# A change to a kernel

A Trainium2 kernel in Tile for eight cores. Each change is traced through the code before it is run; then its result is given, and at the end why.

## The inputs

From the reference program:

~~~python
D_MODEL = 2048
BATCH = 1
SEQ = 512
DEPTH = 1
HEAD_DIM = 128
N_HEADS = D_MODEL // HEAD_DIM
N_HEADS_A = N_HEADS // 2
N_HEADS_B = N_HEADS - N_HEADS_A
WIDTH_A = N_HEADS_A * HEAD_DIM
WIDTH_B = N_HEADS_B * HEAD_DIM
DIL_CONFIGS = ((128, 1), (512, 4), (2048, 16))
DIL_BLOCK = 128
NSA_KV_GROUPS = 2
NSA_HPG = N_HEADS_B // NSA_KV_GROUPS
KV_WIDTH_B = NSA_KV_GROUPS * HEAD_DIM
CMP_BLOCK = 32
CMP_STRIDE = 16
CMP_HIDDEN = 2 * HEAD_DIM
SEL_BLOCK = 64
SEL_TOP_N = 16
SEL_FORCED_LOCAL = 2
SEL_Q_CHUNK = 64
FORCE_BONUS = 1.0e3
WIN_SIZE = 512
WIN_BLOCK = 128
N_GATES = 3
FFN_HIDDEN = -(-(8 * D_MODEL) // (3 * 256)) * 256
RMS_EPS = 1e-6
NEG_INF = -1e30
COL_SIZES = (WIDTH_A, WIDTH_A, WIDTH_A,
             WIDTH_B,
             KV_WIDTH_B, KV_WIDTH_B,
             KV_WIDTH_B, KV_WIDTH_B,
             KV_WIDTH_B, KV_WIDTH_B,
             N_HEADS_B * N_GATES)
P_IN = sum(COL_SIZES)
kernel_name = "hybrid_dilated_nsa_swiglu_block"
def setup_float32(seed: int = 0) -> dict:
    key = jax.random.key(0)
    ks = jax.random.split(key, 20)
    f32 = jnp.float32
    nrm = lambda k, shape, fan_in: jax.random.normal(k, shape, f32) * (fan_in ** -0.5)
    gain = lambda k, shape: 1.0 + 0.02 * jax.random.normal(k, shape, f32)
    return {
        "x": jax.random.normal(ks[0], (BATCH, SEQ, D_MODEL), f32),
        "norm1_g": gain(ks[1], (DEPTH, D_MODEL)),
        "w_in": nrm(ks[2], (DEPTH, D_MODEL, P_IN), D_MODEL),
        "cmp_pe_k": 0.1 * jax.random.normal(ks[3], (DEPTH, CMP_BLOCK, HEAD_DIM), f32),
        "cmp_w1_k": nrm(ks[4], (DEPTH, CMP_BLOCK * HEAD_DIM, CMP_HIDDEN), CMP_BLOCK * HEAD_DIM),
        "cmp_w2_k": nrm(ks[5], (DEPTH, CMP_HIDDEN, HEAD_DIM), CMP_HIDDEN),
        "cmp_pe_v": 0.1 * jax.random.normal(ks[6], (DEPTH, CMP_BLOCK, HEAD_DIM), f32),
        "cmp_w1_v": nrm(ks[7], (DEPTH, CMP_BLOCK * HEAD_DIM, CMP_HIDDEN), CMP_BLOCK * HEAD_DIM),
        "cmp_w2_v": nrm(ks[8], (DEPTH, CMP_HIDDEN, HEAD_DIM), CMP_HIDDEN),
        "grp_norm_a": gain(ks[9], (DEPTH, WIDTH_A)),
        "grp_norm_b": gain(ks[10], (DEPTH, WIDTH_B)),
        "w_out": nrm(ks[11], (DEPTH, WIDTH_A + WIDTH_B, D_MODEL), WIDTH_A + WIDTH_B),
        "norm2_g": gain(ks[12], (DEPTH, D_MODEL)),
        "w_gate": nrm(ks[13], (DEPTH, D_MODEL, FFN_HIDDEN), D_MODEL),
        "w_up": nrm(ks[14], (DEPTH, D_MODEL, FFN_HIDDEN), D_MODEL),
        "w_down": nrm(ks[15], (DEPTH, FFN_HIDDEN, D_MODEL), FFN_HIDDEN),
        "final_g": gain(ks[16], (D_MODEL,)),
    }
def setup_float32(seed=0):
    import zlib
    import numpy as np
    out = dict(_drawn_inputs(seed))
    spreads = {}
    factors = {'norm1_g': 2.71,
     'cmp_pe_k': 8.0,
     'grp_norm_a': 15.389,
     'grp_norm_b': 15.802,
     'norm2_g': 5.2,
     'final_g': 8.433,
     'cmp_pe_v': 3.109}
    for name, (base, spread) in spreads.items():
        noise = np.random.default_rng([zlib.crc32(name.encode()), seed]).standard_normal(out[name].shape)
        drawn = base * np.exp(spread * noise) if base else spread * noise
        out[name] = __import__('jax').numpy.asarray(drawn.astype(out[name].dtype))
    for name, factor in factors.items():
        out[name] = (out[name] * factor).astype(out[name].dtype)
    return out
def setup_inputs():
    return {k: jnp.asarray(v).astype(jnp.bfloat16) for k, v in setup_float32(0).items()}
~~~

## The kernel

This version passes the check below. Parts that the changes do not touch are left out, as marked.

~~~python
import numpy as np
import concourse.bass as bass
from concourse import mybir
from concourse.libnrt import (
    PhysicalAddress,
    get_dma_mask_from_physical,
    logical_to_physical_core_id,
)
BF = mybir.dt.bfloat16
F32 = mybir.dt.float32
ACTF = mybir.ActivationFunctionType
ALU = mybir.AluOpType
AX = mybir.AxisListType
S, D, HD = 512, 2048, 128
FF = 5632
FC = FF // 8
# ... lines 17 to 31 left out
def _tables():
# ... lines 33 to 38 left out
    mult = ((d >= 0) & (d <= 128)).astype(int) + ((d >= 0) & (d % 4 == 0)) + ((d >= 0) & (d % 16 == 0))
    lnm = np.where(mult > 0, np.log(np.maximum(mult, 1)), 0.0)
    t = np.arange(512).reshape(4, 128).T[:, :, None]
# ... lines 42 to 44 left out
    for r in range(8):
        out[r, :, 0:512] = np.where(mult > 0, -sa[r] * d + lnm, NEG)
        out[r, :, 512:1024] = np.where(d >= 0, -sb[r] * d, NEG)
        out[r, :, 1024:] = np.where(rel >= 0, -sb[r] * rel, NEG).reshape(128, 124)
    return out
def _group_plan(node_parity):
    phys_of = [logical_to_physical_core_id(lg, node_parity, trn_type="TRN2") for lg in range(NODE)]
    progs = {}
    for lg, ps in enumerate(phys_of):
        first = lg - lg % 4
        taken, writes = 0, []
        for pd in phys_of[first : first + 4]:
            free = get_dma_mask_from_physical(ps, pd) & ~taken
            mine = [e for e in range(16) if free >> e & 1][:4]
            assert len(mine) == 4
            eng = sum(1 << e for e in mine)
            taken |= eng
            writes.append((pd, eng))
        progs[ps] = (lg % 8, writes)
    return progs
def _group_send(tc, cc, sem, pieces_of_rank):
    plans = {}
    for arm in tc.SwitchCoreId([mybir.EngineType.Pool], n=4 * NODE):
        par = arm.node_id_4 & 1
        if par not in plans:
            plans[par] = _group_plan(par)
        rank, writes = plans[par][arm.pa.phys]
        trs = []
        for pd, eng in writes:
            pa = PhysicalAddress.from_phys(pd)
            pieces = [
                ([src], [bass.Dst(dst, rid=pa.rid, pnc=pa.pnc, write_sem=sem.sem)])
                for src, dst in pieces_of_rank(rank)
            ]
            trs.append(bass.RemoteDMATransfer(dma_engine_mask=eng, pieces=pieces))
        cc.remote_dma_fused(trs)
def kernel(tc, ins, outs):
    nc = tc.nc
    out = outs[0]
    pid = nc.partition_id()
    r4 = pid % 4
    G8 = [list(range(8))]
    v, s, g, te = nc.vector, nc.scalar, nc.gpsimd, nc.tensor
    tabs_d = nc.inline_tensor(_tables(), "biastabs")
    ident_d = nc.inline_tensor(np.eye(128, dtype=np.float32), "ident32")
    bo = np.kron(np.eye(16), np.ones((8, 8))).astype(np.float32)
    sel8_d = nc.inline_tensor(np.tile(np.eye(8, dtype=np.float32), (1, 16)), "sel8")
    blk_d = nc.inline_tensor(bo, "blockones")
    with (
        tc.sbuf_pool(name="cst", bufs=1) as cst,
        tc.sbuf_pool(name="ovl", bufs=1) as ovl,
        tc.sbuf_pool(name="wk", bufs=3) as wk,
        tc.sbuf_pool(name="wp", bufs=8) as wp,
        tc.psum_pool(name="pmm", bufs=2) as pmm,
        tc.psum_pool(name="psc", bufs=2) as psc,
        tc.psum_pool(name="ptp", bufs=2) as ptp,
        tc.psum_pool(name="pac", bufs=2) as pac,
    ):
        T = lambda name, shape, dt=BF: cst.tile(shape, dt, name=name)
        O = lambda name, shape, off, dt=BF: ovl.tile(shape, dt, name=name, offset=off)
        xt = [O(f"xt{i}", [128, D], 40960 + 4096 * i) for i in range(4)]
        ident = T("ident", [128, 128], F32)
        identb = T("identb", [128, 128])
        ones32 = T("ones32", [128, 128], F32)
        vec1, vecs = T("vec1", [16, 128]), T("vecs", [128, 128])
        wd = O("wd", [128, 16, 512], 0)
        wt = O("wt", [128, 16, 196], 16384)
        tabs = T("tabs", [128, 1148], F32)
# ... lines 113 to 119 stand in the diff
        gf8 = O("gf8", [8, 256], 63488)
        sel8 = O("sel8", [8, 128], 64000, F32)
        sel8b = O("sel8b", [8, 128], 64512)
        blk = T("blk", [128, 128], F32)
        x2 = ins["x"][0]
        w_in = ins["w_in"][0].rearrange("(k p) c -> p k c", p=128)
        sy = nc.sync
        flow = []
        def ld(dst, src, depth=3):
            inst = sy.dma_start(out=dst, in_=src)
            if len(flow) >= depth:
                tc.add_manual_dep(
                    inst.ins,
                    flow[-depth].ins.name,
                    mybir.DependencyInfo(mybir.DependencyClass.Sync, mybir.DependencyReason.DATA),
                    reason="bounded prefetch queue",
                )
            flow.append(inst)
        def wcol(dst, off, n):
            ld(dst, w_in[:, :, bass.ds(off, n)])
        ld(xt[0][:], x2[0:128, :])
# ... lines 141 to 147 stand in the diff
        s.dma_start(out=vecs[32:64, :], in_=ins["cmp_pe_k"][0])
        s.dma_start(out=vecs[64:96, :], in_=ins["cmp_pe_v"][0])
        hi3 = (r4 + 1) // 4
        g128 = (pid // 4) * 128
        r2 = r4 // 2
        wcol(wd[:, :, 0:128], r4 * 256 + hi3 * 256 + g128 + 4096, 128)
# ... lines 154 to 179 stand in the diff
        ld(sel8[:], sel8_d[:, :], 2)
        wdv = ins["w_down"][0]
        for j in range(5):
            ld(wdn[:, j, :], wdv[128 * j : 128 * j + 128, :], 2)
        ld(wdn[0:64, 5, :], wdv[640:704, :], 2)
        v.tensor_copy(identb[:], ident[:])
        v.memset(ones32[:], 1.0)
        mhalf = T("mhalf", [128, 8], F32)
        v.memset(mhalf[:], -0.5)
        onesb = T("onesb", [128, 4])
        v.memset(onesb[:], 0.0)
        v.memset(onesb[:, 0:1], 1.0)
        v.memset(onesb[:, 3:4], 1.0)
        vps = ptp.tile([128, 1024], BF, tag="tp")
        te.transpose(vps[:, 0:16], vec1[:], identb[0:16, 0:16])
        g1c = T("g1c", [128, 16], F32)
        v.tensor_copy(g1c[:], vps[:, 0:16])
# ... lines 197 to 211 stand in the diff
                return sems.pop(0)
            def bcast(dst, src, **kw):
                sem = take()
                n = cc.remote_dma_broadcast_einops(dst, src, remote_sem=sem, **kw)
                cc.wait_inc(sem, n, acquire=[dst])
            def rsqrt_cols(dst, src, mul, n):
                tmp = wk.tile([128, 8], F32, tag="rsq")
                v.tensor_scalar(tmp[:, 0:n], src, mul, EPS, op0=ALU.mult, op1=ALU.add)
                g.tensor_tensor(dst, tmp[:, 0:n], mhalf[:, 0:n], op=ALU.pow)
            def bcast_cols(dst, cols, n):
                ps = ptp.tile([128, 512], F32, tag="tp")
                for i in range(n):
                    dg = wk.tile([128, 128], F32, tag="dg32")
                    v.tensor_scalar(dg[:], ident[:], cols[:, i : i + 1], None, op0=ALU.mult)
                    te.matmul(ps[:, 128 * i : 128 * i + 128], ones32[:], dg[:], start=True, stop=True)
                v.tensor_copy(dst, ps[:, 0 : 128 * n])
            xT = O("xT", [128, 16, S], 24576)
            ssq = T("ssq", [128, 4], F32)
            rstd = T("rstd", [128, 4], F32)
            rbc = T("rbc", [128, S], F32)
            junk = O("junk", [128, D], 65536)
            junk2 = T("junk2", [128, 256])
            kvT = T("kvT", [128, S])
            kaT, qaT, qbT = T("kaT", [128, S]), T("qaT", [128, S]), T("qbT", [128, S])
            vA = T("vA", [128, 4, 128])
            vsw = T("vsw", [128, 4, 64])
            gates = T("gates", [128, 4, 3], F32)
            def in_norm(h):
                for i in (2 * h, 2 * h + 1):
                    s.activation(junk[:], xt[i][:], ACTF.Square, accum_out=ssq[:, i : i + 1])
                    for q in range(2):
                        ps = ptp.tile([128, 8, 128], BF, tag="tp")
                        for j in range(8):
                            k = 8 * q + j
                            te.transpose(ps[:, j, :], xt[i][:, 128 * k : 128 * k + 128], identb[:])
                        v.tensor_tensor(
                            xT[:, 8 * q : 8 * q + 8, 128 * i : 128 * i + 128],
                            ps[:],
# ... lines 250 to 262 stand in the diff
                    v.scalar_tensor_tensor(dst[:, hs], ps[:, 0:256], scl, rbc[:, hs], op0=ALU.mult, op1=ALU.mult)
            def tok(h):
                for i in (2 * h, 2 * h + 1):
                    ps = pmm.tile([128, 512], F32, tag="mm")
                    for k in range(16):
                        te.matmul(ps[:, 0:67], xT[:, k, 128 * i : 128 * i + 128], wt[:, k, 128:195], start=k == 0, stop=k == 15)
                    rc = rstd[:, i : i + 1]
                    s.activation(vsw[:, i, :], ps[:, 0:64], ACTF.Copy, scale=rc)
                    gx = wk.tile([128, 3], F32, tag="gx")
                    v.tensor_scalar(gx[:], ps[:, 64:67], rc, 0.5, op0=ALU.mult, op1=ALU.mult)
                    gt = wk.tile([128, 3], F32, tag="gt")
                    s.activation(gt[:], gx[:], ACTF.Tanh)
                    v.tensor_scalar(gates[:, i, :], gt[:], 0.5, 0.5, op0=ALU.mult, op1=ALU.add)
            def va(h):
                ps = pmm.tile([128, 512], F32, tag="mm")
                for ii in range(2):
                    i = 2 * h + ii
                    for k in range(16):
# ... lines 281 to 349 stand in the diff
                v.tensor_tensor_reduce(sb[:, 0:n], sps, tab, -1.0, 1e20 if floor else 3e38, ALU.add, ALU.min, nm[:])
                pb = wk.tile([128, 512], BF, tag="pb")
                rs = wk.tile([128, 1], F32, tag="rs")
                s.activation(pb[:, 0:n], sb[:, 0:n], ACTF.Exp, bias=nm[:], scale=-1.0, accum_out=rs[:])
                if floor:
                    v.tensor_scalar(rs[:], rs[:], 1e-30, None, op0=ALU.max)
                ri = wk.tile([128, 1], F32, tag="ri")
                v.reciprocal(ri[:], rs[:])
                dg = wk.tile([128, 128], BF, tag="dgb")
                if gate is None:
                    v.tensor_scalar(dg[:], identb[:], ri[:], None, op0=ALU.mult)
# ... lines 361 to 404 stand in the diff
                            mm.append((vt[:, kb, :], ptb[:, 128 * kb : 128 * kb + 128]))
                for j, (l, r) in enumerate(mm):
                    te.matmul(o, l, r, start=j == 0, stop=j == len(mm) - 1)
                kind, i = sts[0][0:2]
                h, a = i // 2, 0 if kind == "A" else 1
                cs = slice(128 * (i % 2), 128 * (i % 2) + 128)
                s.activation(osq[h][a][:, cs], o, ACTF.Square)
                v.tensor_scalar(osend[h][a][:, cs], o, vc[:, 2 + a : 3 + a], None, op0=ALU.mult)
            hres = O("hres", [128, 4, 256], 65536, F32)
            osend = [[O(f"osend{h}{a}", [128, 256], 52224 + 1024 * h + 512 * a) for a in range(2)] for h in range(2)]
            sssend = [[T(f"sssend{h}{a}", [1, 256]) for a in range(2)] for h in range(2)]
            hsend = [O(f"hsend{h}", [128, 2, 256], 54272 + 1024 * h) for h in range(2)]
            s2send = [T(f"s2send{h}", [128, 2], F32) for h in range(2)]
            osq = [[O(f"osq{h}{a}", [128, 256], 56320 + 512 * a) for a in range(2)] for h in range(2)]
            def send_o(h, a):
                ps = pac.tile([128, 512], F32, tag="acc")
                te.matmul(ps[0:1, 0:256], onesb[:, 0:1], osq[h][a][:], start=True, stop=True)
                s.copy(sssend[h][a][:], ps[0:1, 0:256])
                bcast(oall[h][a][:], osend[h][a][:], repeat="R p f -> S p R f")
                bcast(ssall[h][a][:], sssend[h][a][:], repeat="R a f -> S (R a) f")
            def out_part(h, a):
                pss = psc.tile([128, 512], F32, tag="sc")
                for ii in range(2):
                    cs = slice(128 * ii, 128 * ii + 128)
                    te.matmul(pss[:, ii : ii + 1], ssall[h][a][:, cs], onesb[0:8, 0:1], start=True, stop=True)
                ro = wk.tile([128, 2], F32, tag="ro")
                rsqrt_cols(ro[:], pss[:, 0:2], 1.0 / 1024, 2)
                ps = pmm.tile([128, 512], F32, tag="mm")
                for ii in range(2):
                    i = 2 * h + ii
                    cs = slice(128 * ii, 128 * ii + 128)
# ... lines 436 to 441 stand in the diff
                for ii in range(2):
                    i = 2 * h + ii
                    cs = slice(128 * ii, 128 * ii + 128)
                    hh_ = hres[:, i, :]
                    hb = wk.tile([128, 256], BF, tag="hb")
                    v.tensor_copy(hb[:], hh_)
                    s.activation(junk2[:], hh_, ACTF.Square, accum_out=s2send[h][:, ii : ii + 1])
                    pt = ptp.tile([128, 1024], BF, tag="tp")
                    for j in range(2):
                        te.transpose(pt[:, 128 * j : 128 * j + 128], hb[:, 128 * j : 128 * j + 128], identb[:])
                        v.tensor_scalar(hsend[h][:, j, cs], pt[:, 128 * j : 128 * j + 128], vc[:, j : j + 1], None, op0=ALU.mult)
                bcast(hall[h][:].rearrange("p (r a) f -> p r a f", a=2), hsend[h][:], repeat="R p a f -> S p R a f")
                bcast(s2all[h][:], s2send[h][:], repeat="R p a -> S p R a")
            actT = O("actT", [128, 6, S], 57344)
            def ffn_half(h):
                hs = slice(256 * h, 256 * h + 256)
                s2 = wk.tile([128, 2], F32, tag="s2")
                v.tensor_reduce(s2[:], s2all[h][:].rearrange("p r a -> p a r"), axis=AX.X, op=ALU.add)
                r2 = wk.tile([128, 2], F32, tag="r2")
# ... lines 461 to 470 stand in the diff
                    v.tensor_tensor(gg[0:n, :], pg[0:n, 0:256], rb[0:n, :], op=ALU.mult)
                    sg = wk.tile([128, 256], F32, tag="pb", name="sg")
                    s.activation(sg[0:n, :], gg[0:n, :], ACTF.Tanh, scale=0.5)
                    v.scalar_tensor_tensor(gg[0:n, :], sg[0:n, :], 1.0, gg[0:n, :], op0=ALU.add, op1=ALU.mult)
                    return gg
                def act_of(gg, pu, j, n):
                    uu = wp.tile([128, 256], F32, tag="ptb", name="uu")
# ... lines 478 to 487 stand in the diff
                if 0 in cs:
                    pbs[i] = O(f"pbuf{i}", [128, D], 24576 + 4096 * i)
                pb = pbs[i]
                for c in cs:
                    ps = pmm.tile([128, 512], F32, tag="mm")
                    for k in range(6):
                        kk = 128 if k < 5 else 64
                        te.matmul(
                            ps[:], actT[0:kk, k, 128 * i : 128 * i + 128], wdn[0:kk, k, 512 * c : 512 * c + 512],
                            start=k == 0, stop=k == 5,
                        )
                    if c % 2:
                        s.copy(pb[:, 512 * c : 512 * c + 512], ps[:])
                    else:
                        v.tensor_copy(pb[:, 512 * c : 512 * c + 512], ps[:])
            def down_send(i):
                pb = pbs[i]
                own = pb[:, bass.ds(pid * 256, 256)]
                v.tensor_tensor(own, own, hres[:, i, :], op=ALU.add)
                bcast(prec[i][:], pb[:], rearrange="R (S p) (f n) -> S (p f) R n", sizes={"S": 8, "p": 16, "f": 8})
            def fin_sum(i):
                ps = psc.tile([128, 512], F32, tag="sc")
                for r in range(8):
                    te.matmul(ps[:, 0:256], identb[:], prec[i][:, r, :], start=r == 0, stop=r == 7)
                sq = wk.tile([128, 1], F32, tag="sq")
                s.activation(junk2[:], ps[:, 0:256], ACTF.Square, accum_out=sq[:])
                return ps, sq
            def fin_out(i, ps, sq):
                p1 = pac.tile([128, 512], F32, tag="acc")
                te.matmul(p1[:, 0:1], blk[:], sq[:], start=True, stop=True)
                rf = wk.tile([128, 1], F32, tag="rf")
                rsqrt_cols(rf[:], p1[:, 0:1], 1.0 / D, 1)
                fs = O(f"fs{i}", [128, 256], 52224 + 512 * i)
                v.scalar_tensor_tensor(fs[:], ps[:, 0:256], rf[:], gf[:], op0=ALU.mult, op1=ALU.mult)
                bcast(fall[i], fs[:], repeat="R p n -> S p R n")
                ov = out[0, 128 * i : 128 * i + 128, :].rearrange("(r t) (f n) -> t f r n", t=16, f=8)
                sy.dma_start(out=ov, in_=fall[i])
            pbs = {}
            def final_gain():
                v.tensor_copy(sel8b[:], sel8[:])
                gps = ptp.tile([128, 512], F32, tag="tp")
                te.matmul(gps[:, 0:256], sel8b[:], gf8[:], start=True, stop=True)
# ... lines 530 to 599 stand in the diff
                ffn_half(0)
                ffn_half(1)
                final_gain()
                down_cols(0, (0, 1, 2, 3))
                down_send(0)
                for i in range(1, 4):
                    down_cols(i, (0, 1, 2))
                    st = fin_sum(i - 1)
                    down_cols(i, (3,))
                    fin_out(i - 1, *st)
                    down_send(i)
                fin_out(3, *fin_sum(3))
~~~

## The check

Each version is built for the chip and then run in the instruction-level simulator with its race detector on. The run must end, and the outputs must be finite and agree with the reference within bounds. A version can fail by a data race, a semaphore race, a deadlock, NaN or inf, wrong values, a read of memory that it has not written, or a refusal by the build. The simulator fills memory that was never written with NaN and refuses most reads of bytes that still belong to an earlier tile. Tile gives a tile its slot at its first write; tiles of one tag take their slots in the order in which the code first writes them, while other ready work may be reordered; a deadlock over slots is found when the kernel is built.

## Change 1, to the kernel above

~~~diff
--- before.py
+++ after.py
@@ -113,7 +113,8 @@
         w1k, w1v = O("w1k", [128, 8, 256], 57344), O("w1v", [128, 8, 256], 61440)
         w2k, w2v = T("w2k", [128, 2, 128]), T("w2v", [128, 2, 128])
         wo = T("wo", [128, 16, 256])
-        wgu = [O("wgu0", [128, 4, 2 * FC], 40960)] + [T(f"wgu{i}", [128, 4, 2 * FC]) for i in range(1, 4)]
+        wga = [O("wga0", [128, 4, 768], 40960)] + [T(f"wga{i}", [128, 4, 768]) for i in range(1, 4)]
+        wgb = [O("wgb0", [128, 4, 640], 47104)] + [T(f"wgb{i}", [128, 4, 640]) for i in range(1, 4)]
         wdn = O("wdn", [128, 6, D], 0)
         xown = T("xown", [128, 4, 256])
         gf = O("gf", [128, 256], 64768)
@@ -141,7 +142,8 @@
         s.dma_start(out=ident[:], in_=ident_d[:, :])
         g.memset(vecs[:], 0.0)
         ld(vec1[:], ins["norm1_g"][0].rearrange("(k p) -> k p", p=128))
-        ld(xt[1][:], x2[128:256, :])
+        for i in range(1, 4):
+            ld(xt[i][:], x2[128 * i : 128 * i + 128, :])
         s.dma_start(out=vecs[0:2, :], in_=ins["norm2_g"][0].rearrange("(k p) -> k p", p=128))
         s.dma_start(out=vecs[2:3, :], in_=ins["grp_norm_a"][0:1, :])
         s.dma_start(out=vecs[3:4, :], in_=ins["grp_norm_b"][0:1, :])
@@ -154,26 +156,27 @@
         wcol(wt[:, :, 128:192], r2 * 384 + r4 * 64 + g128 + 4864, 64)
         wcol(wt[:, :, 192:195], pid * 3 + 5632, 3)
         wcol(wd[:, :, 384:512], pid * 128 + 3072, 128)
-        ld(xt[2][:], x2[256:384, :])
-        ld(xt[3][:], x2[384:512, :])
         ld(tabs[:], tabs_d[bass.ds(pid, 1), :, :].squeeze(0))
         for w1, nm in ((w1k, "cmp_w1_k"), (w1v, "cmp_w1_v")):
             ld(w1[:], ins[nm][0].rearrange("(l p) c -> p l c", p=128)[:, bass.ds(r4 * 8, 8), :])
-        wcol(wt[:, :, 0:128], pid * 128 + 2048, 128)
         wcol(wd[:, :, 128:256], pid * 128 + 1024, 128)
         wcol(wd[:, :, 256:384], pid * 128, 128)
         for w2, nm in ((w2k, "cmp_w2_k"), (w2v, "cmp_w2_v")):
             ld(w2[:], ins[nm][0].rearrange("(j p) c -> p j c", p=128))
+        wcol(wt[:, :, 0:128], pid * 128 + 2048, 128)
         wov = ins["w_out"][0].rearrange("(k p) c -> p k c", p=128)
-        for k in (0, 8):
-            ld(wo[:, k : k + 8, :], wov[:, k : k + 8, :], 2)
+        for k in (8, 12, 0, 4):
+            ld(wo[:, k : k + 4, :], wov[:, k : k + 4, :])
         ld(xown[:], x2.rearrange("(i p) c -> p i c", p=128)[:, :, bass.ds(pid * 256, 256)], 2)
         wgv = ins["w_gate"][0].rearrange("(k p) c -> p k c", p=128)
         wuv = ins["w_up"][0].rearrange("(k p) c -> p k c", p=128)
-        for k in range(0, 16, 4):
-            ld(wgu[k // 4][:, :, 0:704], wgv[:, k : k + 4, :], 2)
-            ld(wgu[k // 4][:, :, 704:768], wuv[:, k : k + 4, 640:704], 2)
-            ld(wgu[k // 4][:, :, 768:1408], wuv[:, k : k + 4, 0:640], 2)
+        for q in range(4):
+            ld(wga[q][:, :, 0:384], wgv[:, 4 * q : 4 * q + 4, 0:384], 2)
+            ld(wga[q][:, :, 384:768], wuv[:, 4 * q : 4 * q + 4, 0:384], 2)
+        for q in range(4):
+            ld(wgb[q][:, :, 0:320], wgv[:, 4 * q : 4 * q + 4, 384:704], 2)
+            ld(wgb[q][:, :, 320:384], wuv[:, 4 * q : 4 * q + 4, 640:704], 2)
+            ld(wgb[q][:, :, 384:640], wuv[:, 4 * q : 4 * q + 4, 384:640], 2)
         ld(blk[:], blk_d[:, :], 2)
         gfv = ins["final_g"].rearrange("(f n) -> f n", f=8)
         ld(gf8[:], gfv, 2)
@@ -197,15 +200,14 @@
         vc = T("vc", [128, 128], F32)
         kT = [T(f"kT{t}", [128, 528]) for t in range(4)]
         vS, vW = T("vS", [128, 4, 128]), T("vW", [128, 4, 128])
-        NB = (15, 16)
-        hpr = [T(f"hpr{h}", [128, 4, 4 * NB[h]], F32) for h in range(2)]
+        hpr = T("hpr", [128, 4, 124], F32)
         oall = [[T(f"oall{h}{a}", [128, 8, 256]) for a in range(2)] for h in range(2)]
         ssall = [[T(f"ssall{h}{a}", [8, 256]) for a in range(2)] for h in range(2)]
         hall = [T(f"hall{h}", [128, 16, 256]) for h in range(2)]
         s2all = [T(f"s2all{h}", [128, 8, 2], F32) for h in range(2)]
         prec = [oall[h][a] for h in range(2) for a in range(2)]
         fall = [hall[i // 2][:, 8 * (i % 2) : 8 * (i % 2) + 8, :] for i in range(4)]
-        shared = kT + [vS, vW] + hpr + oall[0] + oall[1] + ssall[0] + ssall[1] + hall + s2all
+        shared = kT + [vS, vW, hpr] + oall[0] + oall[1] + ssall[0] + ssall[1] + hall + s2all
         with tc.collective(replica_groups=G8, shared_outs=[b[:] for b in shared], sems=24) as cc:
             sems = list(cc.sems)
             def take():
@@ -250,13 +252,16 @@
                             g1c[:, 8 * q : 8 * q + 8].unsqueeze(2).to_broadcast([128, 8, 128]),
                             op=ALU.mult,
                         )
+            def in_rstd(h):
                 rsqrt_cols(rstd[:, 2 * h : 2 * h + 2], ssq[:, 2 * h : 2 * h + 2], 1.0 / D, 2)
                 bcast_cols(rbc[:, 256 * h : 256 * h + 256], rstd[:, 2 * h : 2 * h + 2], 2)
-            def dmaj(h, j, dst, scl):
+            def dmaj(h, j, dst, scl, mid=None):
                 hs = slice(256 * h, 256 * h + 256)
                 ps = pmm.tile([128, 512], F32, tag="mm")
                 for k in range(16):
                     te.matmul(ps[:, 0:256], wd[:, k, 128 * j : 128 * j + 128], xT[:, k, hs], start=k == 0, stop=k == 15)
+                if mid is not None:
+                    mid(h)
                 if scl is None:
                     v.tensor_tensor(dst[:, hs], ps[:, 0:256], rbc[:, hs], op=ALU.mult)
                 else:
@@ -281,69 +286,58 @@
                         te.matmul(
                             ps[:, 128 * ii : 128 * ii + 128], xT[:, k, 128 * i : 128 * i + 128], wt[:, k, 0:128], start=k == 0, stop=k == 15
                         )
+                for ii in range(2):
+                    i = 2 * h + ii
                     s.activation(vA[:, i, :], ps[:, 128 * ii : 128 * ii + 128], ACTF.Copy, scale=rstd[:, i : i + 1])
             def vec_cols():
                 vps2 = ptp.tile([128, 1024], BF, tag="tp")
                 te.transpose(vps2[:, 0:128], vecs[:], identb[:])
                 v.tensor_copy(vc[:], vps2[:, 0:128])
-            def send_kv(h):
-                hs = slice(256 * h, 256 * h + 256)
+            def send_kv():
                 sem = take()
                 def pieces(rank):
                     r = rank % 4
-                    pc = [(kvT[:, hs], kT[r][:, hs])]
                     dst = (vS, vW)[r // 2]
                     c = 64 * (r % 2)
-                    for i in (2 * h, 2 * h + 1):
+                    pc = [(kvT[:], kT[r][:, 0:S])]
+                    for i in range(4):
                         pc.append((vsw[:, i, :], dst[:, i, c : c + 64]))
                     return pc
                 _group_send(tc, cc, sem, pieces)
-                cc.wait_inc(
-                    sem, 16, acquire=[t[:, hs] for t in kT] + [t[:, 2 * h : 2 * h + 2, :] for t in (vS, vW)], expected_ns=2500
-                )
+                cc.wait_inc(sem, 16, acquire=[t[:, 0:S] for t in kT] + [vS[:], vW[:]], expected_ns=2500)
             kcmp = T("kcmp", [128, 31])
-            vcmp = [T("vcmp0", [15, 128]), T("vcmp1", [31, 128])]
+            vcmp = T("vcmp", [31, 128])
             hh = T("hh", [128, 2, 2, 31])
-            def compress1(h):
-                nb, c0 = NB[h], 15 * h
-                kp = O(f"kp{h}", [128, 2, 8, 16], 69632 + 512 * h)
+            def compress1():
+                kp = O("kp", [128, 2, 8, 31], 69632)
                 ps = pac.tile([128, 512], F32, tag="acc")
                 for t, w1 in enumerate((w1k, w1v)):
-                    src = kT[t][:, bass.ds(r4 * 8 + 16 * c0, 16 * nb)].rearrange("p (c l) -> p l c", l=16)[:, 0:8, :]
-                    pe = vc[:, bass.ds(r4 * 8 + 32 + 32 * t, 8)].unsqueeze(2).to_broadcast([128, 8, nb])
-                    v.tensor_tensor(kp[:, t, :, 0:nb], src, pe, op=ALU.add)
+                    src = kT[t][:, bass.ds(r4 * 8, 496)].rearrange("p (c l) -> p l c", l=16)[:, 0:8, :]
+                    pe = vc[:, bass.ds(r4 * 8 + 32 + 32 * t, 8)].unsqueeze(2).to_broadcast([128, 8, 31])
+                    v.tensor_tensor(kp[:, t, :, :], src, pe, op=ALU.add)
                     for j in range(2):
-                        o = (2 * t + j) * nb
+                        o = (2 * t + j) * 31
                         for l in range(8):
-                            te.matmul(
-                                ps[:, o : o + nb], w1[:, l, 128 * j : 128 * j + 128], kp[:, t, l, 0:nb], start=l == 0, stop=l == 7
-                            )
-                hs = O(f"hs{h}", [128, 4 * nb], 70656 + 256 * h, F32)
-                v.tensor_copy(hs[:], ps[:, 0 : 4 * nb])
+                            te.matmul(ps[:, o : o + 31], w1[:, l, 128 * j : 128 * j + 128], kp[:, t, l, :], start=l == 0, stop=l == 7)
+                hs = O("hs", [128, 124], 70656, F32)
+                v.tensor_copy(hs[:], ps[:, 0:124])
                 sem = take()
-                _group_send(tc, cc, sem, lambda rank: [(hs[:], hpr[h][:, rank % 4, :])])
-                cc.wait_inc(sem, 16, acquire=[hpr[h][:]], expected_ns=2500)
-            def compress2(h):
-                nb, c0 = NB[h], 15 * h
-                hx = wk.tile([128, 64], F32, tag="hx")
-                v.tensor_reduce(hx[:, 0 : 4 * nb], hpr[h][:].rearrange("p r f -> p f r"), axis=AX.X, op=ALU.add)
-                th = wk.tile([128, 64], F32, tag="th")
-                s.activation(th[:, 0 : 4 * nb], hx[:, 0 : 4 * nb], ACTF.Tanh, scale=0.5)
-                v.tensor_scalar(th[:, 0 : 4 * nb], th[:, 0 : 4 * nb], 0.5, 0.5, op0=ALU.mult, op1=ALU.add)
-                v.tensor_tensor(
-                    hh[:, :, :, c0 : c0 + nb],
-                    hx[:, 0 : 4 * nb].rearrange("p (t j c) -> p t j c", t=2, j=2),
-                    th[:, 0 : 4 * nb].rearrange("p (t j c) -> p t j c", t=2, j=2),
-                    op=ALU.mult,
-                )
+                _group_send(tc, cc, sem, lambda rank: [(hs[:], hpr[:, rank % 4, :])])
+                cc.wait_inc(sem, 16, acquire=[hpr[:]], expected_ns=2500)
+            def compress2():
+                hx = wk.tile([128, 124], F32, tag="hx")
+                v.tensor_reduce(hx[:], hpr[:].rearrange("p r f -> p f r"), axis=AX.X, op=ALU.add)
+                th = wk.tile([128, 124], F32, tag="th")
+                s.activation(th[:], hx[:], ACTF.Tanh, scale=0.5)
+                v.tensor_scalar(th[:], th[:], 0.5, 0.5, op0=ALU.mult, op1=ALU.add)
+                v.tensor_tensor(hh[:].rearrange("p t j c -> p (t j c)"), hx[:], th[:], op=ALU.mult)
                 ps = pac.tile([128, 512], F32, tag="acc")
                 for j in range(2):
-                    te.matmul(ps[:, 0:nb], w2k[:, j, :], hh[:, 0, j, c0 : c0 + nb], start=j == 0, stop=j == 1)
-                n = c0 + nb
+                    te.matmul(ps[:, 0:31], w2k[:, j, :], hh[:, 0, j, :], start=j == 0, stop=j == 1)
                 for j in range(2):
-                    te.matmul(ps[0:n, 128:256], hh[:, 1, j, 0:n], w2v[:, j, :], start=j == 0, stop=j == 1)
-                s.copy(kcmp[:, c0 : c0 + nb], ps[:, 0:nb])
-                s.copy(vcmp[h][:], ps[0:n, 128:256])
+                    te.matmul(ps[0:31, 128:256], hh[:, 1, j, :], w2v[:, j, :], start=j == 0, stop=j == 1)
+                s.copy(kcmp[:], ps[:, 0:31])
+                s.copy(vcmp[:], ps[0:31, 128:256])
             def soft(sps, n, tab, gate, floor):
                 sb = wk.tile([128, 512], F32, tag="sb")
                 nm = wk.tile([128, 1], F32, tag="nm")
@@ -361,44 +355,59 @@
                 else:
                     v.tensor_scalar(dg[:], identb[:], ri[:], gate, op0=ALU.mult, op1=ALU.mult)
                 return pb, dg
-            def Sc(kind, i):
-                h = i // 2
-                sps = psc.tile([128, 512], F32, tag="sc")
+            def score_of(kind, i):
                 qs = slice(128 * i, 128 * i + 128)
                 if kind == "C":
-                    n, qT, kk = (15, 31)[h], qbT, kcmp
-                    tab, gate = tabs[:, 1024 + 31 * i : 1024 + 31 * i + n], gates[:, i, 0:1]
-                else:
-                    n = 128 * (i + 1)
-                    qT, kk = {"A": (qaT, kaT), "S": (qbT, kT[2]), "W": (qbT, kT[3])}[kind]
-                    t0 = (0 if kind == "A" else 512) + 384 - 128 * i
-                    tab = tabs[:, t0 : t0 + n]
-                    gate = {"A": None, "S": gates[:, i, 1:2], "W": gates[:, i, 2:3]}[kind]
-                te.matmul(sps[:, 0:n], qT[:, qs], kk[:, 0:n], start=True, stop=True)
-                pb, dg = soft(sps[:, 0:n], n, tab, gate, kind == "C")
-                return [kind, i, n, pb, dg]
-            def P(st):
-                kind, i, n, pb, dg = st
+                    n = 15 if i < 2 else 31
+                    return n, qbT[:, qs], kcmp[:, 0:n], tabs[:, 1024 + 31 * i : 1024 + 31 * i + n], gates[:, i, 0:1]
+                n = 128 * (i + 1)
+                qT, kk, t0, gate = {
+                    "A": (qaT, kaT, 0, None),
+                    "S": (qbT, kT[2], 512, gates[:, i, 1:2]),
+                    "W": (qbT, kT[3], 512, gates[:, i, 2:3]),
+                }[kind]
+                t0 += 384 - 128 * i
+                return n, qT[:, qs], kk[:, 0:n], tabs[:, t0 : t0 + n], gate
+            def Sc(kinds, i):
+                sps = psc.tile([128, 512], F32, tag="sc")
+                o, todo, sts = 0, [], []
+                for kind in kinds:
+                    n, q, k, tab, gate = score_of(kind, i)
+                    te.matmul(sps[:, o : o + n], q, k, start=True, stop=True)
+                    todo.append((kind, n, sps[:, o : o + n], tab, gate))
+                    o += n
+                for kind, n, sp, tab, gate in todo:
+                    pb, dg = soft(sp, n, tab, gate, kind == "C")
+                    sts.append([kind, i, n, pb, dg])
+                return sts
+            def P(sts, eng):
                 pt = ptp.tile([128, 512], F32, tag="tp")
                 ptb = wp.tile([128, 512], BF, tag="ptb")
-                if kind == "C":
-                    te.matmul(pt[0:n, 0:128], pb[:, 0:n], dg[:], start=True, stop=True)
-                    v.tensor_copy(ptb[0:n, 0:128], pt[0:n, 0:128])
+                o = 0
+                for st in sts:
+                    kind, i, n, pb, dg = st
+                    if kind == "C":
+                        te.matmul(pt[0:n, 0:128], pb[:, 0:n], dg[:], start=True, stop=True)
+                        st.append(ptb[0:n, 0:128])
+                    else:
+                        for kb in range(i + 1):
+                            te.matmul(
+                                pt[:, o + 128 * kb : o + 128 * kb + 128], pb[:, 128 * kb : 128 * kb + 128], dg[:], start=True, stop=True
+                            )
+                        st.append(ptb[:, o : o + n])
+                        o += n
+                rows, cols = (sts[0][2], 128) if sts[0][0] == "C" else (128, o)
+                if eng is s:
+                    s.copy(ptb[0:rows, 0:cols], pt[0:rows, 0:cols])
                 else:
-                    for kb in range(i + 1):
-                        te.matmul(pt[:, 128 * kb : 128 * kb + 128], pb[:, 128 * kb : 128 * kb + 128], dg[:], start=True, stop=True)
-                    if kind == "W":
-                        v.tensor_copy(ptb[:, 0:n], pt[:, 0:n])
-                    else:
-                        s.copy(ptb[:, 0:n], pt[:, 0:n])
-                st.append(ptb)
+                    v.tensor_copy(ptb[0:rows, 0:cols], pt[0:rows, 0:cols])
             def V(sts):
                 ops = pac.tile([128, 512], F32, tag="acc")
                 o = ops[:, 0:128]
                 mm = []
                 for kind, i, n, pb, dg, ptb in sts:
                     if kind == "C":
-                        mm.append((vcmp[i // 2][:], ptb[0:n, 0:128]))
+                        mm.append((vcmp[0:n, :], ptb))
                     else:
                         vt = {"A": vA, "S": vS, "W": vW}[kind]
                         for kb in range(i + 1):
@@ -436,6 +445,9 @@
                     po = ps[:, 256 * ii : 256 * ii + 256]
                     for r in range(8):
                         te.matmul(po, oall[h][a][:, r, cs], wo[:, 8 * a + r, :], start=r == 0, stop=r == 7)
+                for ii in range(2):
+                    i = 2 * h + ii
+                    po = ps[:, 256 * ii : 256 * ii + 256]
                     base = xown[:, i, :] if a == 1 else hres[:, i, :]
                     v.scalar_tensor_tensor(hres[:, i, :], po, ro[:, ii : ii + 1], base, op0=ALU.mult, op1=ALU.add)
             def out_fin(h):
@@ -461,10 +473,10 @@
                 rsqrt_cols(r2[:], s2[:], 1.0 / D, 2)
                 rb = O(f"rb{h}", [128, 256], 69632 + 1024 * h, F32)
                 bcast_cols(rb[:], r2, 2)
-                def proj(c0):
+                def proj(w4, c0):
                     ps = pmm.tile([128, 512], F32, tag="mm")
                     for k in range(16):
-                        te.matmul(ps[:, 0:256], wgu[k // 4][:, k % 4, c0 : c0 + 128], hall[h][:, k, :], start=k == 0, stop=k == 15)
+                        te.matmul(ps[:, 0:256], w4[k // 4][:, k % 4, c0 : c0 + 128], hall[h][:, k, :], start=k == 0, stop=k == 15)
                     return ps
                 def gate_of(pg, n):
                     gg = wk.tile([128, 256], F32, tag="sb", name="gg")
@@ -478,10 +490,11 @@
                     v.scalar_tensor_tensor(uu[0:n, :], pu, 0.5, rb[0:n, :], op0=ALU.mult, op1=ALU.mult)
                     v.tensor_tensor(actT[0:n, j, hs], gg[0:n, :], uu[0:n, :], op=ALU.mult)
                 for j in range(5):
-                    gg = gate_of(proj(128 * j), 128)
-                    pu = proj(768 + 128 * j)
+                    w4, g0, u0 = (wga, 128 * j, 384 + 128 * j) if j < 3 else (wgb, 128 * j - 384, 128 * j)
+                    gg = gate_of(proj(w4, g0), 128)
+                    pu = proj(w4, u0)
                     act_of(gg, pu[:, 0:256], j, 128)
-                pg = proj(640)
+                pg = proj(wgb, 256)
                 gg = gate_of(pg, 64)
                 act_of(gg, pg[64:128, 0:256], 5, 64)
             def down_cols(i, cs):
@@ -530,70 +543,64 @@
                 v.tensor_copy(gf[:], gps[:, 0:256])
             with tc.manual_schedule(engines={mybir.EngineType.PE}):
                 in_norm(0)
-                dmaj(0, 0, kvT, None)
+                in_norm(1)
+                dmaj(0, 0, kvT, None, in_rstd)
+                dmaj(1, 0, kvT, None, in_rstd)
                 vec_cols()
                 tok(0)
-                send_kv(0)
+                tok(1)
+                send_kv()
                 dmaj(0, 3, qbT, SCALE)
-                in_norm(1)
-                dmaj(1, 0, kvT, None)
-                tok(1)
-                send_kv(1)
-                s0, s1 = Sc("S", 0), Sc("S", 1)
                 dmaj(1, 3, qbT, SCALE)
-                P(s0)
-                w0 = Sc("W", 0)
-                P(s1)
-                w1_ = Sc("W", 1)
-                compress1(0)
-                P(w0)
-                P(w1_)
+                b0 = Sc("SW", 0)
+                b1 = Sc("SW", 1)
+                compress1()
+                P(b0, s)
+                P(b1, s)
                 s2 = Sc("S", 2)
-                va(0)
-                P(s2)
                 w2_ = Sc("W", 2)
-                compress2(0)
-                c0 = Sc("C", 0)
-                P(w2_)
-                c1 = Sc("C", 1)
-                compress1(1)
-                P(c0)
-                P(c1)
-                V([s0, w0, c0])
-                V([s1, w1_, c1])
-                send_o(0, 1)
                 dmaj(0, 1, kaT, None)
+                P(s2, s)
+                P(w2_, v)
                 s3 = Sc("S", 3)
                 w3 = Sc("W", 3)
-                va(1)
-                P(s3)
-                P(w3)
-                compress2(1)
+                compress2()
                 dmaj(0, 2, qaT, SCALE)
+                c0, c1 = Sc("C", 0), Sc("C", 1)
+                P(s3, s)
+                P(w3, v)
+                P(c0, v)
+                P(c1, v)
+                a0 = Sc("A", 0)
+                a1 = Sc("A", 1)
+                V(b0 + c0)
+                V(b1 + c1)
+                send_o(0, 1)
                 c2, c3 = Sc("C", 2), Sc("C", 3)
-                a0 = Sc("A", 0)
-                P(c2)
-                a1 = Sc("A", 1)
-                P(c3)
-                V([s2, w2_, c2])
-                V([s3, w3, c3])
-                P(a0)
-                P(a1)
+                P(a0, s)
+                P(a1, s)
+                va(0)
+                P(c2, v)
+                P(c3, v)
+                V(a0)
+                V(a1)
+                send_o(0, 0)
+                V(s2 + w2_ + c2)
+                V(s3 + w3 + c3)
                 send_o(1, 1)
-                V([a0])
-                V([a1])
-                send_o(0, 0)
                 dmaj(1, 1, kaT, None)
                 dmaj(1, 2, qaT, SCALE)
+                a2 = Sc("A", 2)
+                a3 = Sc("A", 3)
+                va(1)
                 out_part(0, 1)
-                a2, a3 = Sc("A", 2), Sc("A", 3)
+                P(a2, s)
+                P(a3, s)
+                V(a2)
+                V(a3)
+                send_o(1, 0)
+                out_part(0, 0)
                 out_part(1, 1)
-                P(a2)
-                P(a3)
-                out_part(0, 0)
-                V([a2])
-                V([a3])
-                send_o(1, 0)
                 out_fin(0)
                 out_part(1, 0)
                 out_fin(1)
~~~

### Trace

**Step 1, inventory.**
- Weights: `wgu` becomes `wga` (768 columns) and `wgb` (640). Overlay offsets are 40960 and 47104.
- Loads: `xt[1..3]` come early, `wt[:, :, 0:128]` comes later, `wo` comes in four pieces, and the gate/up pieces are reordered.
- Shared buffers: one `hpr` [128,4,124] replaces two.
- `in_norm` loses its rstd part. `in_rstd` is called through `mid` inside `dmaj`.
- `va` and `out_part`: the evacuations move behind all matmuls.
- `send_kv`, `compress1`, `compress2`: once over the full length instead of per half. `vcmp` is one tile, and `hx`/`th` grow.
- `Sc`/`P`/`V`: scores of several kinds share one bank, and `P` takes an engine.
- `proj` takes a weight list, and the PE order is rewritten.

**Step 2, weight columns.** Is each FFN column where `proj` reads it?
- `wga` holds gate 0:384 at 0 and up 0:384 at 384. j=0 reads 0 and 384; j=2 reads 256 and 640, ending at 768.
- `wgb` holds gate 384:704 at 0, up 640:704 at 320 and up 384:640 at 384. j=3 reads 0 and 384; j=4 reads 128 and 512, ending at 640.
- The last `proj(wgb, 256)` takes gate 640:704 in rows 0:64 and up 640:704 in rows 64:128, which `pg[64:128, 0:256]` expects.

All columns are written before use.

**Step 3, overlay bytes.**
- `wga0` is 4·768·2 = 6144 bytes, 40960 to 47104. `wgb0` is 5120 bytes, ending at 52224, where `osend` starts. Both lie on `xt0..2`, whose last readers are in `in_norm`, now first on PE.
- `kp` is 2·8·31·2 = 992 bytes, 69632 to 70624. `hs` is 496 bytes from 70656. `rb0` and `rb1` reuse them after compress.
- `wdn` covers `wd` and `wt`, last read by `va(1)` and `dmaj(1, 2, ...)`. It is the last prefetch, so nothing needed earlier queues behind it. `gf8` waits for `w1v`, released in `compress1`, whose inputs load earlier.

No cycle appears through the loads.

**Step 4, space.** `wga`+`wgb` equal `wgu`, and `hpr` stays at 1984 bytes. `hx`/`th` add about 1.4 KiB over three slots, and one `vcmp` goes. The printed tiles sum to roughly 204,000 bytes (cst near 107,000, ovl near 71,700, wk near 17,200, wp 8,192). The Trainium skill's SBUF page leaves about 208 KiB, so roughly 9,000 bytes remain, and the growth fits.

**Step 5, rstd.** Does anything read `rbc` or `rstd` unwritten? `dmaj(0, 0, kvT, None, in_rstd)` calls `mid(h)` before reading `rbc[:, hs]`; h=1 likewise. `tok`, `va` and the later `dmaj` calls follow. `ssq` has all four columns from `in_norm(0)` and `in_norm(1)`. `bcast_cols` takes a `tp` bank while `mm` is held, so no slot conflict arises.

**Step 6, the kv exchange.** `kvT[:]` goes to `kT[r][:, 0:S]`, plus four `vsw` pieces. Should `wait_inc(sem, 16)` rise with five pieces? The passing code waits 16 with three pieces and with one, so the count does not follow the pieces: four senders with four engines each. The acquires cover all destinations. Both `tok` calls and both kv `dmaj` calls precede the send.

**Step 7, compression.** For r4=3, `bass.ds(24, 496)` ends at 520 ≤ 528. The largest element read is 24+480+7 = 511, inside the received 512. PSUM offsets are 0, 31, 62 and 93, and each group ends before the next starts. The PSUM page's warning on two open groups is therefore not met. `hpr[:, rank % 4, :]` fills four parts; `hh` flattens as (t j c), matching `(2 * t + j) * 31`. `vcmp[0:n, :]` with n=15 or 31 reads written rows.

**Step 8, banks in Sc and P.** `Sc("SW", 1)` uses 256+256 = 512 fp32, exactly one bank; `P` uses the same 512 columns. All are single matmuls with start, so a later start clears bits but not data. Readers come after both matmuls, and Tile orders accesses to one bank by different engines.

For C, `pt[0:n, 0:128]` is written and `ptb[0:n, 0:128]` copied. List lengths are 5 in `P` and 6 in `V`. `b0 + c0` concatenates lists properly.

**Step 9, slots of `pb` and `dgb` (three).** The old order kept at most three live. Now `Sc("SW", 0)` and `Sc("SW", 1)` want four: S0, W0, S1, W1. Does W1 block its own release? W1's Exp waits until `P(b0, s)` has read S0's `pb`.

PE order is scores, `compress1`, `P(b0, s)`. `compress1` needs `kp` from Vector and no `pb`; those adds are other ready work and may pass W1's blocked `dg`. Only PE is fixed by `manual_schedule`. `P(b0, s)` needs only S0 and W0, so it runs, frees two, and W1 proceeds before `P(b1, s)`.

Second place: S3, W3, C0, C1. C1 waits for `P(s3, s)`, next on PE and independent of C1.

Third: A0, A1, C2, C3. C3 waits for `P(a0, s)`, again next. `sb` and `nm` free at Exp, so they follow the same chain. The `sc` banks free at the reduce, before any `pb` is needed.

**Step 10, `ptb` (eight).** b0, b1, s2, w2, s3, w3, c0, c1 make exactly eight, then `V(b0 + c0)` and `V(b1 + c1)` free four. a0, a1, c2, c3 bring it to eight again, then `V(a0)` frees. A ninth is never wanted before a release.

**Step 11, order of data.**
- `a0` and `a1` follow `dmaj(0, 1)` and `dmaj(0, 2)`; `a2` and `a3` follow the h=1 pair.
- `V(a0)` follows `va(0)`, and `V(a2)` follows `va(1)`.
- S2 follows `dmaj(1, 3)`, and the C scores follow `compress2`.
- Every `out_part(h, a)` follows its `send_o(h, a)`, so cores cannot wait on each other in a ring.
- `out_part(h, 1)` writes `hres` before `out_part(h, 0)` reads it, and `out_fin(h)` follows both.
- Reuse of `oall` as `prec` still follows every peer's `hall[h]` send, which comes after its `out_part(h, ·)`.

**Step 12, forecast.** No fault was found. The riskiest place is the fourth live `pb` against three slots, closed by `P(b0, s)` depending only on S0 and W0 and by Vector and Scalar being free to pass blocked work. What remains is a builder stricter about blocked slots than described. The forecast is a pass.

Verdict before the run: it passes the check (chance of passing: 83 in 100).

### Result

The version passed the check.

## Why change 1 passed

A near version read memory that it had not written, or went out of bounds:

~~~text
concourse.bass_interp.WorkerFailure: Worker process crashed during simulation: 1 (exit code 1), 2 (exit code 1), 3 (exit code 1), 4 (exit code 1), 5 (exit code 1), 7 (exit code 1), 8 (exit code 1)
Worker 1 raised RuntimeError: Attempt to read data for sbuf tensor rbc_253 (id: 64) accessed memory that's uninitialized
(The other workers' errors are in this exception's `raised`, and on stderr.)
~~~

From that version to this one:

~~~diff
--- before.py
+++ after.py
@@ -256,9 +256,11 @@
                 rsqrt_cols(rstd[:, 2 * h : 2 * h + 2], ssq[:, 2 * h : 2 * h + 2], 1.0 / D, 2)
                 bcast_cols(rbc[:, 256 * h : 256 * h + 256], rstd[:, 2 * h : 2 * h + 2], 2)
-            def dmaj(h, j, dst, scl):
+            def dmaj(h, j, dst, scl, mid=None):
                 hs = slice(256 * h, 256 * h + 256)
                 ps = pmm.tile([128, 512], F32, tag="mm")
                 for k in range(16):
                     te.matmul(ps[:, 0:256], wd[:, k, 128 * j : 128 * j + 128], xT[:, k, hs], start=k == 0, stop=k == 15)
+                if mid is not None:
+                    mid(h)
                 if scl is None:
                     v.tensor_tensor(dst[:, hs], ps[:, 0:256], rbc[:, hs], op=ALU.mult)
@@ -543,8 +545,6 @@
                 in_norm(0)
                 in_norm(1)
-                dmaj(0, 0, kvT, None)
-                in_rstd(0)
-                dmaj(1, 0, kvT, None)
-                in_rstd(1)
+                dmaj(0, 0, kvT, None, in_rstd)
+                dmaj(1, 0, kvT, None, in_rstd)
                 vec_cols()
                 tok(0)
~~~

The change could most easily have broken at the rstd split. `in_norm` no longer ends with `rsqrt_cols` and `bcast_cols`, so `rbc` is written only when `in_rstd` runs, while `dmaj` scales its PSUM result by `rbc[:, hs]`. The new `dmaj` calls `mid(h)` after its sixteen matmuls and before `v.tensor_tensor(dst[:, hs], ps[:, 0:256], rbc[:, hs], op=ALU.mult)`. With `dmaj(0, 0, kvT, None, in_rstd)` and `dmaj(1, 0, kvT, None, in_rstd)`, both halves of `rbc` and `rstd` are written before they are first read.

The near version called `dmaj(0, 0, kvT, None)` and only then `in_rstd(0)`. The multiply stood ahead of the only writer of those columns, and Tile takes dependencies from the order in which the code accesses a tile, so no dependency could put the write first. The message `sbuf tensor rbc_253 ... accessed memory that's uninitialized` names that tile; the multiply in the first `dmaj` is the likely reader. The deciding rule comes from the check, which fails a read of memory not written, and from Tile's dependencies: the columns of a tile that a multiply like this one reads must be written, in code order, before the read.

Four `pb` tiles on three slots also hold: `P(b0, s)` frees S0 and W0 without needing W1.

On a chip. No chip run of this version is shown, and a pass in the simulator leaves that open.

The trace in hindsight. The forecast was right. Step 5 decided it: it asked whether anything reads `rbc` or `rstd` unwritten and closed that with `mid(h)` placed before the read, the very line that separates the near version. The overlay ends 47104 and 52224, the highest element 511, the four live `pb` and the eight live `ptb` all hold. Step 12 named the `pb` slots, not `rbc`, as the riskiest place; the result settles that doubt, since a deadlock over slots would have been found in the build. Step 6 took the count of 16 from four senders with four engines each and the passing code's three pieces; the pass agrees.

To carry over. When a computation is split off and moved to a callback inside its consumer, find the first read of each tile it writes and check that the call stands before that read in code order, once for every half or index.
